# YOCO forward pass: top-k attention, shared key-value dilated attention, two MLPs

A Trainium2 kernel in Tile, and a series of changes to it. Each change is traced through the code, then its result is given.

The matrix products run through `gemm`, `mm3` or `mm_wide`, which work on fp32 operands split into a high and a low float32r part and form three partial products in PSUM. Weights arrive by DMA on the sync queue into `wraw`, the scalar and vector engines split them into `whi` and `wlo` (six pairs of the last product into `xt` slots), and `gemm` keeps its sums in the `acc` tiles of `ps`. The attention code is written as generators: `enqueue` places each one in a queue a fixed number of times, `pump` advances some of them after every `k` of a later `gemm`, and `flush` empties the queue. Transposed activations and attention outputs live in the eight `xt` slots, the residual stream in `h`, and scratch in the tags `b1` to `b4`. Slots are given per tag in the order of first writes, and tracked reads and writes of the tiles order the engines.

## The inputs

The reference program's inputs, by name, type and shape:

~~~text
x: float32 [1, 256, 2048]
a_attn_norm: float32 [1, 2048]
a_w_in: float32 [1, 2048, 4176]
a_w_out: float32 [1, 2048, 2048]
kv_norm: float32 [2048]
w_kv: float32 [2048, 1024]
b_attn_norm: float32 [1, 2048]
b_w_q: float32 [1, 2048, 6144]
b_w_out: float32 [1, 2048, 2048]
mlp_norm: float32 [2, 2048]
w_up: float32 [2, 2048, 8192]
w_down: float32 [2, 8192, 2048]
final_norm: float32 [2048]
~~~

## The kernel

This version passes the check below.

~~~python
from collections import deque
from contextlib import ExitStack
import numpy as np
import concourse.bass as bass
import concourse.tile as tile
from concourse import mybir
from concourse.masks import make_identity
from concourse._compat import with_exitstack
F32 = mybir.dt.float32
F32R = mybir.dt.float32r
AF = mybir.ActivationFunctionType
ALU = mybir.AluOpType
AX = mybir.AxisListType
P = 128
SEQ = 256
NT = SEQ // P
D = 2048
KC = D // P
HD = 128
NH = 16
NKV = 4
REP = NH // NKV
IH = 16
ID = 64
TOPK = 64
DFF = 4 * D
EPS = 1e-6
SCALE = HD ** -0.5
WI_SCALE = (IH ** -0.5) * (ID ** -0.5)
B_GROUPS = ((128, 1), (512, 4), (2048, 16))
NG = len(B_GROUPS)
ROPE_THETA = 500000.0
RH = HD // 4
RI = ID // 4
BIG = 1e30
TAKEN = -3e38
HALF = 512
GW = 1024
SPREAD_A = (15, 14)
SPREAD_B = 15
WARM = 3
CUT_A = 8
CUT_B = 14
Q_W = NH * HD
KV_W = NKV * HD
QI_W = IH * ID
COL_K = Q_W
COL_QI = Q_W + 2 * KV_W
COL_KI = COL_QI + QI_W
NSM = ID + IH
def shape_constants():
    out = []
    for rot in (RH, RI):
        inv = np.float32(ROPE_THETA) ** (-np.arange(0, rot, 2, dtype=np.float32) / np.float32(rot))
        ang = np.arange(SEQ, dtype=np.float32)[:, None] * inv[None, :].astype(np.float32)
        c, s = np.cos(ang), np.sin(ang)
        out += [np.concatenate([c, c], 1), np.concatenate([-s, s], 1)]
    rope = np.concatenate(out, 1).astype(np.float32)
    rope = np.ascontiguousarray(rope.reshape(NT, P, -1).transpose(1, 0, 2))
    t = np.arange(SEQ)
    causal = t[None, :] <= t[:, None]
    cm = np.where(causal, 0.0, BIG).astype(np.float32)
    cm = np.ascontiguousarray(cm.reshape(NT, P, SEQ).transpose(1, 0, 2))
    ms = []
    for b in range(NT):
        q, k = t[b * P:(b + 1) * P, None], t[None, :(b + 1) * P]
        for win, dil in B_GROUPS:
            d = q - k
            ok = (d >= 0) & (d % dil == 0) & (d // dil <= win // dil)
            ms.append(np.where(ok, 0.0, BIG))
    mb = np.ascontiguousarray(np.concatenate(ms, 1).astype(np.float32))
    return rope, cm, mb
@with_exitstack
def yoco_kernel(ctx: ExitStack, tc: tile.TileContext, x, a_w_in, a_w_out, w_kv, b_w_q, b_w_out, w_up, w_down,
                final_norm, c_xt, c_gains, c_rope, c_causal, c_maskb, out):
    nc = tc.nc
    x2, out2 = x[0], out[0]
    const = ctx.enter_context(tc.tile_pool(name="const", bufs=1))
    hpool = ctx.enter_context(tc.tile_pool(name="hpool", bufs=1))
    xtp = ctx.enter_context(tc.tile_pool(name="xtp", bufs=8))
    wp = ctx.enter_context(tc.tile_pool(name="wp", bufs=3))
    keep = ctx.enter_context(tc.tile_pool(name="keep", bufs=1))
    wk = ctx.enter_context(tc.tile_pool(name="wk", bufs=2))
    ps = ctx.enter_context(tc.tile_pool(name="ps", bufs=6, space=bass.MemoryType.PSUM))
    ps2 = ctx.enter_context(tc.tile_pool(name="ps2", bufs=2, space=bass.MemoryType.PSUM))
    def b4(dt=F32):
        return wk.tile([P, 1024], dt, name="b4" + ("r" if dt == F32R else ""), tag="b4", bufs=4)
    def b3(dt=F32):
        return wk.tile([P, 768], dt, name="b3" + ("r" if dt == F32R else ""), tag="b3", bufs=4)
    def b2(dt=F32):
        return wk.tile([P, 512], dt, name="b2" + ("r" if dt == F32R else ""), tag="b2", bufs=10)
    def b1(dt=F32):
        return wk.tile([P, 256], dt, name="b1", tag="b1", bufs=3)
    def small(n, name):
        return wk.tile([P, n], F32, name=name, tag="small", bufs=12)
    def side():
        return ps2.tile([P, HALF], F32, name="side")
    h = [[hpool.tile([P, HALF], F32, name=f"h{t}_{s}") for s in range(4)] for t in range(NT)]
    G_A, G_M0, G_KV, G_B, G_M1 = range(5)
    gT = const.tile([P, 5 * KC], F32, name="gT")
    nc.scalar.dma_start(gT, c_gains)
    ident = const.tile([P, P], F32, name="ident")
    make_identity(nc, ident)
    rope_c = const.tile([P, NT, 2 * RH + 2 * RI], F32, name="rope_c")
    zeros = b2()
    nc.vector.memset(zeros, 0.0)
    idle = side()
    for _ in range(WARM):
        nc.tensor.matmul(idle, zeros[:, :P], zeros, start=True, stop=True)
    queue = deque()
    spread = [0]
    def enqueue(units, over):
        lists = [[g] * n for g, n in units]
        for i in range(max(len(l) for l in lists)):
            queue.extend(l[i] for l in lists if i < len(l))
        spread[0] = over
    def pump():
        n = -(-len(queue) // max(1, spread[0]))
        spread[0] -= 1
        for _ in range(n):
            next(queue.popleft(), None)
    def flush():
        while queue:
            next(queue.popleft(), None)
    def rope(v, heads, half, tok, idx):
        off = 2 * RH if idx else 0
        w = 2 * half
        cc = rope_c[:, tok, off:off + w].unsqueeze(1).to_broadcast([P, heads, w])
        sn = rope_c[:, tok, off + w:off + w + half].unsqueeze(1).to_broadcast([P, heads, half])
        sp = rope_c[:, tok, off + w + half:off + 2 * w].unsqueeze(1).to_broadcast([P, heads, half])
        t = wk.tile([P, 2, heads, w], F32, name="rt", tag="rt", bufs=2)
        nc.vector.tensor_tensor(t[:, 0], v[:, :, :w], cc, op=ALU.mult)
        nc.vector.tensor_tensor(t[:, 1, :, :half], v[:, :, half:w], sn, op=ALU.mult)
        nc.vector.tensor_tensor(t[:, 1, :, half:], v[:, :, :half], sp, op=ALU.mult)
        nc.vector.tensor_tensor(v[:, :, :w], t[:, 0], t[:, 1], op=ALU.add)
    def split(hi, lo, src):
        nc.scalar.copy(hi, src)
        nc.vector.tensor_tensor(lo, src, hi.bitcast(F32), op=ALU.subtract)
    def mm3(o, a_hi, a_lo, b_hi, b_lo, start, stop):
        nc.tensor.matmul(o, a_hi, b_hi, start=start, stop=False)
        nc.tensor.matmul(o, a_hi, b_lo, start=False, stop=False)
        nc.tensor.matmul(o, a_lo, b_hi, start=False, stop=stop)
    def mm_wide(acc, w_hi, w_lo, xk, first, last):
        def both():
            nc.tensor.matmul(acc, w_hi, xk.rearrange("p a t -> p (a t)"), start=first, stop=last)
        if not last:
            both()
        nc.tensor.matmul(acc[:, :SEQ], w_lo, xk[:, 0], start=False, stop=False)
        if last:
            both()
    def sum_halves(acc):
        n = acc.shape[0]
        part, total = b1()[:n], b1()[:n]
        nc.scalar.copy(part, acc[:, SEQ:])
        nc.vector.tensor_tensor(total, acc[:, :SEQ], part, op=ALU.add)
        return total
    def scaled(dst, src, scale, on_act):
        if on_act:
            nc.scalar.activation(dst, src, AF.Copy, scale=scale)
        else:
            nc.vector.tensor_scalar(dst, src, scale, None, op0=ALU.mult)
    def new_xt():
        return xtp.tile([P, 4, 2, SEQ], F32R, name="xt")
    def norm_transpose(c4, which):
        sets = [new_xt() for _ in which]
        for c2 in range(2):
            pt = side().rearrange("p (c t) -> p c t", c=2)
            for j in range(2):
                cc = 2 * c2 + j
                for t in range(NT):
                    nc.tensor.transpose(pt[:, j, t * P:(t + 1) * P], h[t][c4][:, cc * P:(cc + 1) * P], ident)
            for gi, xt in zip(which, sets):
                for j in range(2):
                    cc = 2 * c2 + j
                    g = gT[:, gi * KC + 4 * c4 + cc:gi * KC + 4 * c4 + cc + 1]
                    nc.scalar.activation(xt[:, cc, 0, :], pt[:, j, :], AF.Copy, scale=g)
                    nc.vector.scalar_tensor_tensor(xt[:, cc, 1, :], pt[:, j, :], g, xt[:, cc, 0, :].bitcast(F32),
                                                   op0=ALU.mult, op1=ALU.subtract)
        return sets
    class Stats:
        def __init__(self, parts=4):
            self.ss = wk.tile([P, NT, parts], F32, name="ss", tag=f"ss{parts}", bufs=2 if parts == 4 else 1)
        def add(self, t, s, c0=0, c1=HALF, to=None):
            to = s if to is None else to
            nc.scalar.activation(b2()[:, :c1 - c0], h[t][s][:, c0:c1], AF.Square, accum_out=self.ss[:, t, to:to + 1])
        def mean(self):
            v = wk.tile([P, NT], F32, name="rv", tag="rv", bufs=2)
            nc.vector.tensor_reduce(v, self.ss, axis=AX.X, op=ALU.add)
            nc.vector.tensor_scalar(v, v, 1.0 / D, EPS, op0=ALU.mult, op1=ALU.add)
            return v
        def inv_square(self):
            y = wk.tile([P, NT], F32, name="ri", tag="ri", bufs=2)
            nc.vector.reciprocal(y, self.mean())
            return y
        def inv(self):
            v = self.mean()
            y, u = (wk.tile([P, NT], F32, name=n, tag=n, bufs=2) for n in ("ry", "ru"))
            nc.scalar.activation(u, v, AF.Sqrt)
            nc.vector.reciprocal(y, u)
            nc.vector.tensor_tensor(u, y, y, op=ALU.mult)
            nc.vector.tensor_tensor(u, u, v, op=ALU.mult)
            nc.vector.tensor_scalar(u, u, -0.5, 1.5, op0=ALU.mult, op1=ALU.add)
            nc.vector.tensor_tensor(y, y, u, op=ALU.mult)
            return y
    def stat_of(sets):
        return lambda k, hl, t: sets[k // 4][:, k % 4, hl, t * P:(t + 1) * P]
    def load_w(w, r0, nk, cols, width):
        n = len(cols) * width
        raw = wp.tile([P, 2, GW], F32, name="wraw", bufs=3).rearrange("p a b -> p (a b)")[:, :nk * n]
        raw = raw.rearrange("p (k c) -> p k c", k=nk)
        joined = all(c == cols[0] + i * width for i, c in enumerate(cols))
        for i, c in enumerate(cols[:1] if joined else cols):
            m = n if joined else width
            nc.sync.dma_start(raw[:, :, i * width:i * width + m],
                              w[r0:r0 + nk * P, c:c + m].rearrange("(k p) c -> p k c", p=P))
        return raw
    def gemm(stat, ks, w, row0, cols, evac, width=HALF, before=None, first_raw=None):
        wd = len(cols) * width
        parts = [(a, min(a + HALF, wd)) for a in range(0, wd, HALF)]
        acc = [[ps.tile([P, HALF], F32, name="acc") for _ in parts] for _ in range(NT)]
        for k2 in range(ks[0], ks[-1], 2):
            raw = first_raw if first_raw is not None and k2 == 0 else load_w(w, row0 + k2 * P, 2, cols, width)
            for k in (k2, k2 + 1):
                if before is not None:
                    before(k)
                hi = wp.tile([P, GW], F32R, name="whi")
                lo = wp.tile([P, GW], F32R, name="wlo")
                for c0, c1 in parts if first_raw is not None and k == 0 else [(0, wd)]:
                    split(hi[:, c0:c1], lo[:, c0:c1], raw[:, k - k2, c0:c1])
                first, last = k == ks[0], k == ks[-1]
                for t in range(NT):
                    for a, b in ((0, hi), (0, lo), (1, hi)):
                        for i, (c0, c1) in enumerate(parts):
                            nc.tensor.matmul(acc[t][i][:, :c1 - c0], stat(k, a, t), b[:, c0:c1],
                                             start=first and a == 0 and b is hi, stop=last and a == 1)
                pump()
        for t in range(NT):
            for i, (c0, c1) in enumerate(parts):
                evac(t, i, acc[t][i][:, :c1 - c0])
    def transposed_split(dst, srcs):
        pt = side()
        for j, sr in enumerate(srcs):
            nc.tensor.transpose(pt[:, j * P:(j + 1) * P], sr, ident)
        p3 = pt[:, :len(srcs) * P].rearrange("p (j t) -> p j t", t=P)
        nc.scalar.copy(dst[:, 0], p3)
        nc.vector.tensor_tensor(dst[:, 1], p3, dst[:, 0].bitcast(F32), op=ALU.subtract)
    st = Stats()
    xa = []
    rA = []
    def take_x(c4, pieces=1):
        raw = b4().rearrange("p (c t) -> p c t", c=4)
        n = 4 // pieces
        for i in range(0, 4, n):
            nc.sync.dma_start(raw[:, i:i + n], c_xt[:, 4 * c4 + i:4 * c4 + i + n, :])
        return raw
    def split_x(c4, raw):
        xt = new_xt()
        for cc in range(4):
            g = gT[:, G_A * KC + 4 * c4 + cc:G_A * KC + 4 * c4 + cc + 1]
            nc.scalar.activation(xt[:, cc, 0, :], raw[:, cc], AF.Copy, scale=g)
            nc.vector.scalar_tensor_tensor(xt[:, cc, 1, :], raw[:, cc], g, xt[:, cc, 0, :].bitcast(F32),
                                           op0=ALU.mult, op1=ALU.subtract)
        xa.append(xt)
    def arrive(k):
        c4 = k // 4 + 1
        if k % 4 == 0 and c4 < 4:
            split_x(c4, take_x(c4))
        if k >= 8 and k % 2 == 0:
            s = (k - 8) // 2
            for t in range(NT):
                nc.sync.dma_start(h[t][s], x2[t * P:(t + 1) * P, s * HALF:(s + 1) * HALF])
                st.add(t, s)
    raw_x = take_x(0, 2)
    stat = stat_of(xa)
    cols_qi = (COL_QI, COL_QI + HALF)
    raw_w = wp.tile([P, 2, GW], F32, name="wraw", bufs=3)
    for c in range(2):
        nc.sync.dma_start(raw_w[:, 0, c * HALF:(c + 1) * HALF], a_w_in[0, :P, cols_qi[c]:cols_qi[c] + HALF])
    nc.sync.dma_start(raw_w[:, 1], a_w_in[0, P:2 * P, COL_QI:COL_QI + GW])
    split_x(0, raw_x)
    kiT = keep.tile([P, 2, SEQ], F32R, name="kiT")
    wi = [keep.tile([P, IH], F32, name=f"wi{t}") for t in range(NT)]
    maskA = keep.tile([P, NT, SEQ], F32, name="maskA", tag="layer_mask")
    qiT = [[None, None] for _ in range(NT)]
    qis = {}
    def evac_qi(t, s, acc):
        qis[t, s] = b2()
        if s == 0:
            nc.scalar.copy(qis[t, s], acc)
        else:
            nc.vector.tensor_copy(qis[t, s], acc)
    gemm(stat, range(KC), a_w_in[0], 0, cols_qi, evac_qi, before=arrive, first_raw=raw_w)
    nc.scalar.dma_start(rope_c, c_rope)
    cm = b2().rearrange("p (t k) -> p t k", t=NT)
    nc.scalar.dma_start(cm, c_causal)
    def index_keys():
        raw = wp.tile([P, 2, GW], F32, name="wraw", bufs=3).rearrange("p a b -> p (a b)")[:, :KC * NSM]
        nc.sync.dma_start(raw.rearrange("p (k n) -> p k n", n=NSM),
                          a_w_in[0, :, COL_KI:COL_KI + NSM].rearrange("(k p) c -> p k c", p=P))
        acc = ps.tile([P, HALF], F32, name="acc")[:NSM]
        per = KC // 2
        for k0 in range(0, KC, per):
            hi = wp.tile([P, GW], F32R, name="whi")[:, :per * NSM]
            lo = wp.tile([P, GW], F32R, name="wlo")[:, :per * NSM]
            split(hi, lo, raw[:, k0 * NSM:(k0 + per) * NSM])
            for k in range(k0, k0 + per):
                xk = xa[k // 4][:, k % 4]
                r = slice((k - k0) * NSM, (k - k0 + 1) * NSM)
                mm_wide(acc, hi[:, r], lo[:, r], xk, k == 0, k == KC - 1)
        both = sum_halves(acc)
        pt = side()
        for t in range(NT):
            nc.tensor.transpose(pt[:, t * P:t * P + NSM], both[:, t * P:(t + 1) * P], ident[:NSM, :NSM])
        rstd = st.inv()
        rk = wk.tile([P, NT], F32, name="rk", tag="rk", bufs=2)
        nc.vector.tensor_scalar(rk, rstd, -SCALE, None, op0=ALU.mult)
        rA.extend((rstd, rk))
        kps = side()
        for t in range(NT):
            r = rstd[:, t:t + 1]
            kk = wk.tile([P, P], F32, name="kk", bufs=1)
            src = pt[:, t * P:t * P + NSM]
            nc.scalar.activation(kk[:, :ID], src[:, :ID], AF.Copy, scale=r)
            nc.vector.tensor_scalar(wi[t], src[:, ID:], r, r, op0=ALU.mult, op1=ALU.mult)
            nc.vector.tensor_scalar(wi[t], wi[t], WI_SCALE, None, op0=ALU.mult)
            rope(kk[:, :ID].unsqueeze(1), 1, RI // 2, t, True)
            nc.vector.tensor_copy(kk[:, ID:], kk[:, :ID])
            nc.tensor.transpose(kps[:, t * P:(t + 1) * P], kk, ident)
        split(kiT[:, 0], kiT[:, 1], kps[:, :SEQ])
    index_keys()
    def index_queries(t, s, qi):
        rope(qi.rearrange("p (h d) -> p h d", d=ID), HALF // ID, RI // 2, t, True)
        yield
        q = b4(F32R).rearrange("p (a j t) -> p a j t", a=2, j=4)
        transposed_split(q, [qi[:, j * P:(j + 1) * P] for j in range(4)])
        qiT[t][s] = q
        yield
    def select(t):
        nk = (t + 1) * P
        per = HALF // nk
        isc = b2()[:, :nk]
        nc.vector.tensor_scalar(isc, cm[:, t, :nk], -1.0, None, op0=ALU.mult)
        for p0 in range(0, IH // 2, per):
            sp = [side(), side()]
            for j in range(per):
                for e in range(2):
                    q, pr = qiT[t][(p0 + j) // 4], (p0 + j) % 4
                    r = slice(e * ID, (e + 1) * ID)
                    mm3(sp[e][:, j * nk:(j + 1) * nk], q[r, 0, pr, :], q[r, 1, pr, :], kiT[r, 0, :nk], kiT[r, 1, :nk], True, True)
            for e in range(2):
                rl = b2()
                nc.scalar.activation(rl, sp[e], AF.Relu)
                for j in range(per):
                    hh = 2 * (p0 + j) + e
                    nc.vector.scalar_tensor_tensor(isc, rl[:, j * nk:(j + 1) * nk], wi[t][:, hh:hh + 1], isc,
                                                   op0=ALU.mult, op1=ALU.add)
            yield
        for i in range(TOPK // 8):
            m8 = small(8, "m8")
            nc.vector.max(out=m8, in_=isc)
            nc.vector.match_replace(out=isc, in_to_replace=m8, in_values=isc, imm_value=TAKEN)
            if i % 2 == 1:
                yield
        nc.vector.tensor_scalar(isc, isc, -2e38, BIG, op0=ALU.is_gt, op1=ALU.mult)
        nc.vector.tensor_tensor(maskA[:, t, :nk], isc, cm[:, t, :nk], op=ALU.add)
    def index_all():
        for t in range(NT):
            for s in range(2):
                yield from index_queries(t, s, qis[t, s])
        yield from select(0)
        yield from select(1)
    n_index = 4 * 2 + (2 + 4) + (4 + 4) + 1
    enqueue([(index_all(), n_index)], 20)
    kT = keep.tile([P, 2, NKV, SEQ], F32R, name="kT")
    vv = [keep.tile([P, 2, KV_W], F32R, name=f"vv{t}") for t in range(NT)]
    rkv = []
    def evac_kv(t, s, acc):
        rstd, rk = rkv
        if s == 0:
            kS = b2()
            nc.scalar.activation(kS, acc, AF.Copy, scale=rk[:, t:t + 1])
            rope(kS.rearrange("p (h d) -> p h d", d=HD), NKV, RH // 2, t, False)
            transposed_split(kT[:, :, :, t * P:(t + 1) * P], [kS[:, j * P:(j + 1) * P] for j in range(4)])
        else:
            nc.scalar.activation(vv[t][:, 0], acc, AF.Copy, scale=rstd[:, t:t + 1])
            nc.vector.scalar_tensor_tensor(vv[t][:, 1], acc, rstd[:, t:t + 1], vv[t][:, 0].bitcast(F32),
                                           op0=ALU.mult, op1=ALU.subtract)
    rkv[:] = rA
    gemm(stat, range(KC), a_w_in[0], 0, (COL_K, COL_K + KV_W), evac_kv)
    def values(kvh, t, n, probs, oT):
        pTs = []
        for kb in range(t + 1):
            pT = (b4 if n == 4 else b2)(F32R).rearrange("p (a j t) -> p a j t", a=2, j=n)
            transposed_split(pT, [probs(r, kb) for r in range(n)])
            pTs.append(pT)
            yield
        po = side()[:, :n * P]
        for kb in range(t + 1):
            v = vv[kb][:, :, kvh * HD:(kvh + 1) * HD]
            mm3(po, v[:, 0], v[:, 1], pTs[kb][:, 0].rearrange("p j t -> p (j t)"),
                pTs[kb][:, 1].rearrange("p j t -> p (j t)"), kb == 0, kb == t)
        p3 = po.rearrange("p (j t) -> p j t", j=n)
        o = oT[:, :, :, t * P:(t + 1) * P]
        nc.scalar.copy(o[:, :, 0, :], p3)
        nc.vector.tensor_tensor(o[:, :, 1, :], p3, o[:, :, 0, :].bitcast(F32), op=ALU.subtract)
        yield
    def attend_a(kvh, t, qs, oT):
        rope(qs.rearrange("p (h d) -> p h d", d=HD), REP, RH // 2, t, False)
        yield
        q = b4(F32R).rearrange("p (a j t) -> p a j t", a=2, j=4)
        transposed_split(q, [qs[:, j * P:(j + 1) * P] for j in range(4)])
        yield
        nk = (t + 1) * P
        per = HALF // nk
        nm, den, rd = small(REP, "nm"), small(REP, "den"), small(REP, "rd")
        e = b4()
        for r0 in range(0, REP, per):
            sp = side()
            for r in range(r0, r0 + per):
                o = sp[:, (r - r0) * nk:(r - r0 + 1) * nk]
                mm3(o, q[:, 0, r, :], q[:, 1, r, :], kT[:, 0, kvh, :nk], kT[:, 1, kvh, :nk], True, True)
            for r in range(r0, r0 + per):
                o = sp[:, (r - r0) * nk:(r - r0 + 1) * nk]
                er = e[:, r * nk:(r + 1) * nk]
                nc.vector.tensor_tensor_reduce(er, o, maskA[:, t, :nk], 1.0, 3e38, ALU.add, ALU.min, nm[:, r:r + 1])
                nc.scalar.activation(er, er, AF.Exp, bias=nm[:, r:r + 1], scale=-1.0, accum_out=den[:, r:r + 1])
            yield
        nc.vector.reciprocal(rd, den)
        for r in range(REP):
            er = e[:, r * nk:(r + 1) * nk]
            nc.vector.tensor_scalar(er, er, rd[:, r:r + 1], None, op0=ALU.mult)
        yield
        yield from values(kvh, t, REP, lambda r, kb: e[:, r * nk + kb * P:r * nk + (kb + 1) * P], oT)
    def steps_a(t):
        return 2 + (t + 1) + 1 + (t + 1) + 1
    oTs = []
    for pair in range(2):
        got = {}
        def evac_qa(t, s, acc):
            got[s, t] = b2()
            scaled(got[s, t], acc, rA[0][:, t:t + 1], s == 0)
        gemm(stat, range(KC), a_w_in[0], 0, (pair * GW, pair * GW + HALF), evac_qa)
        flush()
        for s in range(2):
            oTs.append(new_xt())
            enqueue([(attend_a(2 * pair + s, t, got[s, t], oTs[-1]), steps_a(t)) for t in range(NT)], SPREAD_A[pair])
    def residual(stats, n, scale=None):
        def evac(t, s, acc):
            hh = h[t][2 * n + s]
            if scale is None:
                nc.vector.tensor_tensor(hh, acc, hh, op=ALU.add)
            else:
                nc.vector.scalar_tensor_tensor(hh, acc, scale()[:, t:t + 1], hh, op0=ALU.mult, op1=ALU.add)
            if stats is not None:
                stats.add(t, 2 * n + s)
        return evac
    def project(oTs, w, gains_next, cut):
        st = Stats()
        sets = [[] for _ in gains_next]
        stat = stat_of(oTs)
        for n in range(2):
            gemm(stat, range(cut), w, 0, (n * GW, n * GW + HALF), residual(None, n))
        flush()
        for n in range(2):
            gemm(stat, range(cut, KC), w, 0, (n * GW, n * GW + HALF), residual(st, n))
            for c4 in (2 * n, 2 * n + 1):
                for i, xt in enumerate(norm_transpose(c4, gains_next)):
                    sets[i].append(xt)
        return st, sets
    st, (xm,) = project(oTs, a_w_out[0], [G_M0], CUT_A)
    NE = DFF // GW
    def mlp(i, xm, st_in, gains_next, final=None):
        us = {}
        r2 = st_in.inv_square()
        def up(f):
            acc = [ps.tile([P, HALF], F32, name="acc") for _ in range(4)]
            for k4 in range(0, KC, 4):
                raw = load_w(w_up[i], k4 * P, 4, (f * HALF,), HALF)
                for k2 in range(k4, k4 + 4, 2):
                    hi = wp.tile([P, GW], F32R, name="whi").rearrange("p (k c) -> p k c", k=2)
                    lo = wp.tile([P, GW], F32R, name="wlo").rearrange("p (k c) -> p k c", k=2)
                    split(hi, lo, raw[:, k2 - k4:k2 - k4 + 2])
                    for c in range(4):
                        cs = slice(c * P, (c + 1) * P)
                        for k in (k2, k2 + 1):
                            mm_wide(acc[c], hi[:, k - k2, cs], lo[:, k - k2, cs], xm[k // 4][:, k % 4], k == 0, k == KC - 1)
            ut = new_xt()
            for c in range(4):
                s, q = sum_halves(acc[c]), b1()
                nc.vector.scalar_tensor_tensor(q, s, 0.0, s, op0=ALU.max, op1=ALU.mult)
                split(ut[:, c, 0], ut[:, c, 1], q)
            us[f] = ut
        st = Stats()
        sets = [[] for _ in gains_next]
        def down(e):
            last = e == NE - 1
            ustat = stat_of([us.pop(2 * e), us.pop(2 * e + 1)])
            for n in range(2):
                gemm(ustat, range(GW // P), w_down[i], e * GW, (n * GW, n * GW + HALF),
                     residual(st if last else None, n, lambda: r2))
                if last and gains_next:
                    for c4 in (2 * n, 2 * n + 1):
                        for j, xt in enumerate(norm_transpose(c4, gains_next)):
                            sets[j].append(xt)
        for e in range(NE):
            up(2 * e)
            up(2 * e + 1)
            if e:
                down(e - 1)
        if final is None:
            down(NE - 1)
            return st, sets
        final(stat_of([us.pop(2 * NE - 2), us.pop(2 * NE - 1)]), w_down[i], (NE - 1) * GW, r2)
    st, (xkv, xq) = mlp(0, xm, st, [G_KV, G_B])
    mb = keep.tile([P, NG * 3 * P], F32, name="mb", tag="layer_mask")
    nc.scalar.dma_start(mb, c_maskb)
    rB = st.inv()
    rkB = wk.tile([P, NT], F32, name="rk", tag="rk", bufs=2)
    nc.vector.tensor_scalar(rkB, rB, -SCALE, None, op0=ALU.mult)
    rkv[:] = [rB, rkB]
    gemm(stat_of(xkv), range(KC), w_kv, 0, (0, KV_W), evac_kv)
    PAIR = 2
    PW = PAIR * HD
    def attend_b(kvh, t, qs, oT):
        nk = (t + 1) * P
        m = mb[:, :NG * P] if t == 0 else mb[:, NG * P:]
        rope(qs.rearrange("p (h d) -> p h d", d=HD), NG * PAIR, RH // 2, t, False)
        yield
        pn = b2()
        for r in range(PAIR):
            nm = small(4, "nmb")
            e = b3()[:, :NG * nk]
            q = b3(F32R).rearrange("p (a g t) -> p a g t", a=2, g=NG)
            transposed_split(q, [qs[:, (g * PAIR + r) * HD:(g * PAIR + r + 1) * HD] for g in range(NG)])
            yield
            per = HALF // nk
            for g0 in range(0, NG, per):
                gs = range(g0, min(NG, g0 + per))
                sp = side()
                for g in gs:
                    mm3(sp[:, (g - g0) * nk:(g - g0 + 1) * nk], q[:, 0, g, :], q[:, 1, g, :],
                        kT[:, 0, kvh, :nk], kT[:, 1, kvh, :nk], True, True)
                w = len(gs) * nk
                init = 3e38 if g0 == 0 else nm[:, 0:1]
                dst = nm[:, 0:1] if g0 == 0 else nm[:, 1:2]
                nc.vector.tensor_tensor_reduce(e[:, g0 * nk:g0 * nk + w], sp[:, :w], m[:, g0 * nk:g0 * nk + w],
                                               1.0, init, ALU.add, ALU.min, dst)
                yield
            nc.scalar.activation(e, e, AF.Exp, bias=dst, scale=-1.0, accum_out=nm[:, 2:3])
            nc.vector.reciprocal(nm[:, 3:4], nm[:, 2:3])
            pr = pn[:, r * nk:(r + 1) * nk]
            nc.vector.tensor_tensor(pr, e[:, :nk], e[:, nk:2 * nk], op=ALU.add)
            nc.vector.tensor_tensor(pr, pr, e[:, 2 * nk:], op=ALU.add)
            nc.vector.tensor_scalar(pr, pr, nm[:, 3:4], None, op0=ALU.mult)
            yield
        yield from values(kvh, t, PAIR, lambda r, kb: pn[:, r * nk + kb * P:r * nk + (kb + 1) * P], oT)
    def steps_b(t):
        return 1 + PAIR * (2 + t + 1) + (t + 1) + 1
    stat = stat_of(xq)
    oTs = []
    for kvh in range(NKV):
        for pr in range(REP // PAIR):
            qb = {}
            def evac_qb(t, i, acc):
                if i == 0:
                    qb[t] = b4()[:, :NG * PW]
                scaled(qb[t][:, i * HALF:i * HALF + acc.shape[1]], acc, rB[:, t:t + 1], (i + t) % 2 == 0)
            gemm(stat, range(KC), b_w_q[0], 0, [g * Q_W + (kvh * REP + pr * PAIR) * HD for g in range(NG)], evac_qb, width=PW)
            flush()
            if pr == 0:
                oTs.append(new_xt())
            enqueue([(attend_b(kvh, t, qb[t], oTs[-1][:, pr * PAIR:(pr + 1) * PAIR]), steps_b(t)) for t in range(NT)], SPREAD_B)
    st, (xm,) = project(oTs, b_w_out[0], [G_M1], CUT_B)
    fg = [b2() for _ in range(4)]
    for s in range(4):
        nc.scalar.dma_start(fg[s], final_norm[s * HALF:(s + 1) * HALF].partition_broadcast(P))
    def final(ustat, w, row0, r2):
        st = Stats(5)
        add = [residual(None, n, lambda: r2) for n in range(2)]
        gained = set()
        def gain(t, s):
            nc.vector.tensor_tensor(h[t][s], h[t][s], fg[s], op=ALU.mult)
            gained.add((t, s))
        def left(t, s, acc):
            add[0](t, s, acc)
            st.add(t, s)
            gain(t, s)
        gemm(ustat, range(GW // P), w, row0, (0, HALF), left)
        nc.scalar.activation(small(1, "root"), fg[0][:, :1], AF.Sqrt, scale=0.0)
        def finish(t):
            ssum, v, u, y = (small(1, n) for n in ("fs", "fv", "fu", "fy"))
            nc.vector.tensor_reduce(ssum, st.ss[:, t], axis=AX.X, op=ALU.add)
            nc.vector.tensor_scalar(v, ssum, 1.0 / D, EPS, op0=ALU.mult, op1=ALU.add)
            nc.scalar.activation(u, v, AF.Sqrt)
            nc.vector.reciprocal(y, u)
            nc.vector.scalar_tensor_tensor(u, y, v, y, op0=ALU.mult, op1=ALU.mult)
            nc.vector.tensor_scalar(u, u, -0.5, 1.5, op0=ALU.mult, op1=ALU.add)
            nc.vector.tensor_tensor(y, y, u, op=ALU.mult)
            for s in (2, 0, 1, 3):
                if (t, s) not in gained:
                    nc.vector.scalar_tensor_tensor(h[t][s], h[t][s], y, fg[s], op0=ALU.mult, op1=ALU.mult)
                elif s == 0:
                    nc.scalar.activation(h[t][s], h[t][s], AF.Copy, scale=y)
                else:
                    nc.vector.tensor_scalar(h[t][s], h[t][s], y, None, op0=ALU.mult)
                nc.sync.dma_start(out2[t * P:(t + 1) * P, s * HALF:(s + 1) * HALF], h[t][s])
        ws = []
        nk = GW // P
        acc = [[ps.tile([P, HALF], F32, name="acc") for _ in range(2)] for _ in range(NT)]
        def product(t, s, k):
            c = slice(s * HALF, (s + 1) * HALF)
            hi, lo = ws[k]
            mm3(acc[t][s], ustat(k, 0, t), ustat(k, 1, t), hi[:, c], lo[:, c], k == 0, k == nk - 1)
        for k in range(nk):
            if k % 2 == 0:
                raw = load_w(w, row0 + k * P, 2, (GW, GW + HALF), HALF)
            if k < 6:
                both = new_xt().rearrange("p c a t -> p (c a t)")
                ws.append((both[:, :GW], both[:, GW:]))
            else:
                ws.append((wp.tile([P, GW], F32R, name="whi"), wp.tile([P, GW], F32R, name="wlo")))
            split(*ws[k], raw[:, k % 2])
            for s in range(2):
                product(0, s, k)
        for s in range(2):
            add[1](0, s, acc[0][s])
            st.add(0, 2 + s)
        nc.vector.memset(st.ss[:, 0, 4:5], 0.0)
        finish(0)
        for k in range(nk):
            product(1, 0, k)
        add[1](1, 0, acc[1][0])
        st.add(1, 2)
        gain(1, 2)
        for k in range(nk):
            product(1, 1, k)
        for i in range(2):
            c = slice(i * HALF // 2, (i + 1) * HALF // 2)
            nc.vector.scalar_tensor_tensor(h[1][3][:, c], acc[1][1][:, c], r2[:, 1:2], h[1][3][:, c],
                                           op0=ALU.mult, op1=ALU.add)
            st.add(1, 3, c.start, c.stop, 3 + i)
        finish(1)
    mlp(1, xm, st, [], final)
_INS = ['x', 'a_w_in', 'a_w_out', 'w_kv', 'b_w_q', 'b_w_out', 'w_up', 'w_down', 'final_norm']
_OUTS = [((1, SEQ, D), 'float32')]
def laid_out(inputs):
    named = {n: np.ascontiguousarray(inputs[n]) for n in _INS}
    named['xt'] = np.ascontiguousarray(inputs['x'][0].T.reshape(KC, P, SEQ).transpose(1, 0, 2))
    gains = [inputs['a_attn_norm'][0], inputs['mlp_norm'][0], inputs['kv_norm'], inputs['b_attn_norm'][0],
             inputs['mlp_norm'][1]]
    named['gains'] = np.ascontiguousarray(np.stack(gains).reshape(-1, P).T)
    named.update(zip(('c_rope', 'c_causal', 'c_maskb'), shape_constants()))
    return named
def kernel(**inputs):
    import concourse.bacc as _bacc
    import concourse.tile as _tile
    from concourse.bass_utils import run_bass_kernel_spmd as _run
    nc = _bacc.Bacc("TRN2", target_bir_lowering=False, num_devices=1)
    arrays, args = {}, []
    named = laid_out({n: np.asarray(a) for n, a in inputs.items()})
    for name, a in named.items():
        arrays[f"in_{name}_dram"] = a
        args.append(nc.dram_tensor(f"in_{name}_dram", a.shape, mybir.dt.from_np(a.dtype), kind="ExternalInput").ap())
    for i, (shape, dtype) in enumerate(_OUTS):
        args.append(nc.dram_tensor(f"out_{i}_dram", shape, mybir.dt.from_np(np.dtype(dtype)), kind="ExternalOutput").ap())
    with _tile.TileContext(nc) as tc:
        yoco_kernel(tc, *args)
    r = _run(nc, [arrays], core_ids=[0])
    return r.results[0]["out_0_dram"]
~~~

## The check

Each version is built for the chip and then run in the instruction-level simulator with its race detector on. The run must end, and the outputs must be finite and agree with the reference within bounds. A version can fail by a data race (a PSUM bank conflict among them), a semaphore race, a deadlock, NaN or inf, wrong values, a read of memory that it has not written, or a refusal by the build. The simulator fills memory that was never written with NaN and refuses most reads of bytes that still belong to an earlier tile. Tile gives a tile its slot at its first write; tiles of one tag take their slots in the order in which the code first writes them, while other ready work may be reordered; a deadlock over slots is found when the kernel is built.

## Change 1, to the kernel above

~~~diff
--- before.py
+++ after.py
@@ -81,8 +81,8 @@
     wp = ctx.enter_context(tc.tile_pool(name="wp", bufs=3))
     keep = ctx.enter_context(tc.tile_pool(name="keep", bufs=1))
     wk = ctx.enter_context(tc.tile_pool(name="wk", bufs=2))
-    ps = ctx.enter_context(tc.tile_pool(name="ps", bufs=6, space=bass.MemoryType.PSUM))
-    ps2 = ctx.enter_context(tc.tile_pool(name="ps2", bufs=2, space=bass.MemoryType.PSUM))
+    ps = ctx.enter_context(tc.tile_pool(name="ps", bufs=7, space=bass.MemoryType.PSUM))
+    ps2 = ctx.enter_context(tc.tile_pool(name="ps2", bufs=1, space=bass.MemoryType.PSUM))
     def b4(dt=F32):
         return wk.tile([P, 1024], dt, name="b4" + ("r" if dt == F32R else ""), tag="b4", bufs=4)
     def b3(dt=F32):
@@ -178,11 +178,10 @@
                                                    op0=ALU.mult, op1=ALU.subtract)
         return sets
     class Stats:
-        def __init__(self, parts=4):
-            self.ss = wk.tile([P, NT, parts], F32, name="ss", tag=f"ss{parts}", bufs=2 if parts == 4 else 1)
-        def add(self, t, s, c0=0, c1=HALF, to=None):
-            to = s if to is None else to
-            nc.scalar.activation(b2()[:, :c1 - c0], h[t][s][:, c0:c1], AF.Square, accum_out=self.ss[:, t, to:to + 1])
+        def __init__(self):
+            self.ss = wk.tile([P, NT, 4], F32, name="ss", tag="ss", bufs=2)
+        def add(self, t, s):
+            nc.scalar.activation(b2(), h[t][s], AF.Square, accum_out=self.ss[:, t, s:s + 1])
         def mean(self):
             v = wk.tile([P, NT], F32, name="rv", tag="rv", bufs=2)
             nc.vector.tensor_reduce(v, self.ss, axis=AX.X, op=ALU.add)
@@ -492,7 +491,7 @@
             us[f] = ut
         st = Stats()
         sets = [[] for _ in gains_next]
-        def down(e):
+        def down(e, final=None):
             last = e == NE - 1
             ustat = stat_of([us.pop(2 * e), us.pop(2 * e + 1)])
             for n in range(2):
@@ -507,10 +506,8 @@
             up(2 * e + 1)
             if e:
                 down(e - 1)
-        if final is None:
-            down(NE - 1)
-            return st, sets
-        final(stat_of([us.pop(2 * NE - 2), us.pop(2 * NE - 1)]), w_down[i], (NE - 1) * GW, r2)
+        down(NE - 1, final)
+        return st, sets
     st, (xkv, xq) = mlp(0, xm, st, [G_KV, G_B])
     mb = keep.tile([P, NG * 3 * P], F32, name="mb", tag="layer_mask")
     nc.scalar.dma_start(mb, c_maskb)
~~~

The change gives the `ps` pool seven slots and `ps2` one, reduces `Stats` to four fixed parts, and passes `final` into `down` instead of calling it in `mlp`. Two things are to be checked: whether `pt`, `kps` and the single `kk` in `index_keys` can each get a slot when `side()` has one, and whether `final` is still run so that `out2` is written.

`idle` has no use after the `WARM` matmuls, so in `index_keys` `pt` can take the one `side` slot. The loop reads `pt` at `t = 0` and again at `t = 1`. Between those reads stands `nc.tensor.transpose(kps[:, t * P:(t + 1) * P], kk, ident)` of `t = 0`, the first write of `kps`, which is a second `side` tile.

That transpose waits for the slot of `pt`. `pt` is free only after the `t = 1` read in `nc.scalar.activation(kk[:, :ID], src[:, :ID], AF.Copy, scale=r)`. This instruction first writes the second `kk`, whose only slot (`bufs=1`) is held by the first `kk`. The first `kk` is free only after the waiting transpose has read it. One `side` slot and one `kk` slot close the circle.

The second place is a second fault: the body of `down(e, final=None)` never names `final`, so no store to `out2` is issued. The circle is met first, because it stops the build, while an unwritten output shows only in a run.

Verdict: it deadlocks.

Result: the version deadlocked.

~~~text
DeadlockException: Deadlock detected!
Tile kk_541 (needed by I-542, InstActivation from kernel.py::322) is waiting for a slot of tag 'kk' (without tag= or offset=, a tile's tag is its name) of pool 'wk' (bufs=1); all of that tag's slots are held by kk_530.
Tile side_529 (needed by I-540, InstMatmult from kernel.py::327) is waiting for a slot of tag 'side' (without tag= or offset=, a tile's tag is its name) of pool 'ps2' (bufs=1); all of that tag's slots are held by side_513.
Tile acc_1424 (needed by I-1434, InstMatmult from kernel.py::233) is waiting for a slot of tag 'acc' (without tag= or offset=, a tile's tag is its name) of pool 'ps' (bufs=7); all of that tag's slots are held by acc_1117, acc_1118, acc_1119, acc_1120, acc_1423, acc_557, acc_559.
[cut]
~~~

## Change 2, to the kernel above

~~~diff
--- before.py
+++ after.py
@@ -81,8 +81,8 @@
     wp = ctx.enter_context(tc.tile_pool(name="wp", bufs=3))
     keep = ctx.enter_context(tc.tile_pool(name="keep", bufs=1))
     wk = ctx.enter_context(tc.tile_pool(name="wk", bufs=2))
-    ps = ctx.enter_context(tc.tile_pool(name="ps", bufs=6, space=bass.MemoryType.PSUM))
-    ps2 = ctx.enter_context(tc.tile_pool(name="ps2", bufs=2, space=bass.MemoryType.PSUM))
+    ps = ctx.enter_context(tc.tile_pool(name="ps", bufs=7, space=bass.MemoryType.PSUM))
+    ps2 = ctx.enter_context(tc.tile_pool(name="ps2", bufs=1, space=bass.MemoryType.PSUM))
     def b4(dt=F32):
         return wk.tile([P, 1024], dt, name="b4" + ("r" if dt == F32R else ""), tag="b4", bufs=4)
     def b3(dt=F32):
@@ -492,12 +492,14 @@
             us[f] = ut
         st = Stats()
         sets = [[] for _ in gains_next]
-        def down(e):
+        def down(e, final=None):
             last = e == NE - 1
             ustat = stat_of([us.pop(2 * e), us.pop(2 * e + 1)])
             for n in range(2):
-                gemm(ustat, range(GW // P), w_down[i], e * GW, (n * GW, n * GW + HALF),
-                     residual(st if last else None, n, lambda: r2))
+                evac = residual(st if last else None, n, lambda: r2)
+                if final is not None:
+                    evac = final(st, n, evac)
+                gemm(ustat, range(GW // P), w_down[i], e * GW, (n * GW, n * GW + HALF), evac)
                 if last and gains_next:
                     for c4 in (2 * n, 2 * n + 1):
                         for j, xt in enumerate(norm_transpose(c4, gains_next)):
@@ -507,10 +509,8 @@
             up(2 * e + 1)
             if e:
                 down(e - 1)
-        if final is None:
-            down(NE - 1)
-            return st, sets
-        final(stat_of([us.pop(2 * NE - 2), us.pop(2 * NE - 1)]), w_down[i], (NE - 1) * GW, r2)
+        down(NE - 1, final)
+        return st, sets
     st, (xkv, xq) = mlp(0, xm, st, [G_KV, G_B])
     mb = keep.tile([P, NG * 3 * P], F32, name="mb", tag="layer_mask")
     nc.scalar.dma_start(mb, c_maskb)
@@ -574,72 +574,32 @@
     fg = [b2() for _ in range(4)]
     for s in range(4):
         nc.scalar.dma_start(fg[s], final_norm[s * HALF:(s + 1) * HALF].partition_broadcast(P))
-    def final(ustat, w, row0, r2):
-        st = Stats(5)
-        add = [residual(None, n, lambda: r2) for n in range(2)]
-        gained = set()
-        def gain(t, s):
+    def finish(t, st):
+        ssum, v, u, y = (small(1, n) for n in ("fs", "fv", "fu", "fy"))
+        nc.vector.tensor_reduce(ssum, st.ss[:, t], axis=AX.X, op=ALU.add)
+        nc.vector.tensor_scalar(v, ssum, 1.0 / D, EPS, op0=ALU.mult, op1=ALU.add)
+        nc.scalar.activation(u, v, AF.Sqrt)
+        nc.vector.reciprocal(y, u)
+        nc.vector.scalar_tensor_tensor(u, y, v, y, op0=ALU.mult, op1=ALU.mult)
+        nc.vector.tensor_scalar(u, u, -0.5, 1.5, op0=ALU.mult, op1=ALU.add)
+        nc.vector.tensor_tensor(y, y, u, op=ALU.mult)
+        for s in (2, 0, 3, 1):
+            if s < 2:
+                nc.scalar.activation(h[t][s], h[t][s], AF.Copy, scale=y)
+            else:
+                nc.vector.scalar_tensor_tensor(h[t][s], h[t][s], y, fg[s], op0=ALU.mult, op1=ALU.mult)
+            nc.sync.dma_start(out2[t * P:(t + 1) * P, s * HALF:(s + 1) * HALF], h[t][s])
+    def final(st, n, evac):
+        def first(t, s, acc):
+            evac(t, s, acc)
             nc.vector.tensor_tensor(h[t][s], h[t][s], fg[s], op=ALU.mult)
-            gained.add((t, s))
-        def left(t, s, acc):
-            add[0](t, s, acc)
-            st.add(t, s)
-            gain(t, s)
-        gemm(ustat, range(GW // P), w, row0, (0, HALF), left)
-        nc.scalar.activation(small(1, "root"), fg[0][:, :1], AF.Sqrt, scale=0.0)
-        def finish(t):
-            ssum, v, u, y = (small(1, n) for n in ("fs", "fv", "fu", "fy"))
-            nc.vector.tensor_reduce(ssum, st.ss[:, t], axis=AX.X, op=ALU.add)
-            nc.vector.tensor_scalar(v, ssum, 1.0 / D, EPS, op0=ALU.mult, op1=ALU.add)
-            nc.scalar.activation(u, v, AF.Sqrt)
-            nc.vector.reciprocal(y, u)
-            nc.vector.scalar_tensor_tensor(u, y, v, y, op0=ALU.mult, op1=ALU.mult)
-            nc.vector.tensor_scalar(u, u, -0.5, 1.5, op0=ALU.mult, op1=ALU.add)
-            nc.vector.tensor_tensor(y, y, u, op=ALU.mult)
-            for s in (2, 0, 1, 3):
-                if (t, s) not in gained:
-                    nc.vector.scalar_tensor_tensor(h[t][s], h[t][s], y, fg[s], op0=ALU.mult, op1=ALU.mult)
-                elif s == 0:
-                    nc.scalar.activation(h[t][s], h[t][s], AF.Copy, scale=y)
-                else:
-                    nc.vector.tensor_scalar(h[t][s], h[t][s], y, None, op0=ALU.mult)
-                nc.sync.dma_start(out2[t * P:(t + 1) * P, s * HALF:(s + 1) * HALF], h[t][s])
-        ws = []
-        nk = GW // P
-        acc = [[ps.tile([P, HALF], F32, name="acc") for _ in range(2)] for _ in range(NT)]
-        def product(t, s, k):
-            c = slice(s * HALF, (s + 1) * HALF)
-            hi, lo = ws[k]
-            mm3(acc[t][s], ustat(k, 0, t), ustat(k, 1, t), hi[:, c], lo[:, c], k == 0, k == nk - 1)
-        for k in range(nk):
-            if k % 2 == 0:
-                raw = load_w(w, row0 + k * P, 2, (GW, GW + HALF), HALF)
-            if k < 6:
-                both = new_xt().rearrange("p c a t -> p (c a t)")
-                ws.append((both[:, :GW], both[:, GW:]))
-            else:
-                ws.append((wp.tile([P, GW], F32R, name="whi"), wp.tile([P, GW], F32R, name="wlo")))
-            split(*ws[k], raw[:, k % 2])
-            for s in range(2):
-                product(0, s, k)
-        for s in range(2):
-            add[1](0, s, acc[0][s])
-            st.add(0, 2 + s)
-        nc.vector.memset(st.ss[:, 0, 4:5], 0.0)
-        finish(0)
-        for k in range(nk):
-            product(1, 0, k)
-        add[1](1, 0, acc[1][0])
-        st.add(1, 2)
-        gain(1, 2)
-        for k in range(nk):
-            product(1, 1, k)
-        for i in range(2):
-            c = slice(i * HALF // 2, (i + 1) * HALF // 2)
-            nc.vector.scalar_tensor_tensor(h[1][3][:, c], acc[1][1][:, c], r2[:, 1:2], h[1][3][:, c],
-                                           op0=ALU.mult, op1=ALU.add)
-            st.add(1, 3, c.start, c.stop, 3 + i)
-        finish(1)
+            if (t, s) == (NT - 1, 1):
+                nc.scalar.activation(small(1, "warm"), fg[0][:, :1], AF.Sqrt, scale=0.0)
+        def second(t, s, acc):
+            evac(t, s, acc)
+            if s == 1:
+                finish(t, st)
+        return second if n else first
     mlp(1, xm, st, [], final)
 _INS = ['x', 'a_w_in', 'a_w_out', 'w_kv', 'b_w_q', 'b_w_out', 'w_up', 'w_down', 'final_norm']
 _OUTS = [((1, SEQ, D), 'float32')]
~~~

The change moves one PSUM slot from `ps2` to `ps` and rewrites the closing product as an ordinary `gemm` in `down`, with `final` wrapping its evacuation and `finish` storing rows. Two things are to be checked: whether every part of `st.ss[:, t]` is written before `finish` reduces it, and whether `pt`, `kps` and `kk` in `index_keys` can all obtain slots with one `side` buffer.

`gemm` calls `evac` with `t` outer and the column half inner. At `n = 0`, `first` runs `residual`, whose `stats.add(t, 2 * n + s)` writes parts 0 and 1 for both values of `t`. At `n = 1`, `second` writes parts 2 and 3 of one `t`, and `finish(t, st)` follows only at `s == 1`. `Stats()` has four parts, so every column of `st.ss[:, t]` is written before `nc.vector.tensor_reduce(ssum, st.ss[:, t], axis=AX.X, op=ALU.add)`. This place holds.

In `index_keys`, `side` now has one slot and `kk` has `bufs=1`. `pt` holds the `side` slot, and its reads are spread over both trips of the loop. Trip 0 fills the first `kk` and ends in the transpose that first writes `kps`, so it needs the slot of `pt`. Trip 1 contains the last reads of `pt`, and one of them writes a new `kk`. The transpose waits for `pt`, `pt` for trip 1, trip 1 for the `kk` slot, and that slot for the transpose. No order of the work satisfies all four.

Verdict: it deadlocks.

Result: the version deadlocked.

~~~text
DeadlockException: Deadlock detected!
Tile kk_541 (needed by I-542, InstActivation from kernel.py::323) is waiting for a slot of tag 'kk' (without tag= or offset=, a tile's tag is its name) of pool 'wk' (bufs=1); all of that tag's slots are held by kk_530.
Tile side_529 (needed by I-540, InstMatmult from kernel.py::328) is waiting for a slot of tag 'side' (without tag= or offset=, a tile's tag is its name) of pool 'ps2' (bufs=1); all of that tag's slots are held by side_513.
Tile acc_1424 (needed by I-1434, InstMatmult from kernel.py::234) is waiting for a slot of tag 'acc' (without tag= or offset=, a tile's tag is its name) of pool 'ps' (bufs=7); all of that tag's slots are held by acc_1117, acc_1118, acc_1119, acc_1120, acc_1423, acc_557, acc_559.
[cut]
~~~

## Change 3, to the kernel above

~~~diff
--- before.py
+++ after.py
@@ -533,10 +533,23 @@
             q = b3(F32R).rearrange("p (a g t) -> p a g t", a=2, g=NG)
             transposed_split(q, [qs[:, (g * PAIR + r) * HD:(g * PAIR + r + 1) * HD] for g in range(NG)])
             yield
-            per = HALF // nk
+            per = 2
             for g0 in range(0, NG, per):
                 gs = range(g0, min(NG, g0 + per))
                 sp = side()
+                if t == 0:
+                    for g in gs:
+                        o = sp[:, (g - g0) * 2 * P:(g - g0 + 1) * 2 * P]
+                        nc.tensor.matmul(o, q[:, 0, g, :], kT[:, :, kvh, :P], start=True, stop=False)
+                        nc.tensor.matmul(o[:, :P], q[:, 1, g, :], kT[:, 0, kvh, :P], start=False, stop=True)
+                    s3 = sp.rearrange("p (g a k) -> p g a k", a=2, k=P)[:, :len(gs)]
+                    e3 = e[:, g0 * P:(g0 + len(gs)) * P].rearrange("p (g k) -> p g k", k=P)
+                    nc.vector.tensor_tensor(e3, s3[:, :, 0], m[:, g0 * P:(g0 + len(gs)) * P].rearrange("p (g k) -> p g k", k=P), op=ALU.add)
+                    init = 3e38 if g0 == 0 else nm[:, 0:1]
+                    dst = nm[:, 0:1] if g0 == 0 else nm[:, 1:2]
+                    nc.vector.tensor_tensor_reduce(e3, e3, s3[:, :, 1], 1.0, init, ALU.add, ALU.min, dst)
+                    yield
+                    continue
                 for g in gs:
                     mm3(sp[:, (g - g0) * nk:(g - g0 + 1) * nk], q[:, 0, g, :], q[:, 1, g, :],
                         kT[:, 0, kvh, :nk], kT[:, 1, kvh, :nk], True, True)
@@ -555,7 +568,7 @@
             yield
         yield from values(kvh, t, PAIR, lambda r, kb: pn[:, r * nk + kb * P:r * nk + (kb + 1) * P], oT)
     def steps_b(t):
-        return 1 + PAIR * (2 + t + 1) + (t + 1) + 1
+        return 1 + PAIR * (2 + 2) + (t + 1) + 1
     stat = stat_of(xq)
     oTs = []
     for kvh in range(NKV):
~~~

The change makes `attend_b` take two groups per step and, for `t == 0`, multiplies the high part of `q` by both halves of `kT` in one matmul, summing the two column blocks on the vector engine. Two things are to be checked: whether the blocks of `sp` hold all three partial products after each `start=True`, and whether `steps_b` equals the number of yields of `attend_b` for each `t`.

For `t == 0` a group owns 256 columns of `sp`, so two groups fill its 512. The `start=True` matmul against `kT[:, :, kvh, :P]` puts high×high in the first 128 columns of `o` and high×low in the other 128. The next matmul adds low×high to `o[:, :P]`. The second group's `start=True` clears the written-bits of the whole bank but no data, as the Trainium skill's PSUM page states, and the first group has finished its add by then. The vector engine adds `s3[:, :, 0]` and then `s3[:, :, 1]` into `e3`, one PSUM input each, so the minimum is taken over all three products.

`NG` is 3, so `range(0, NG, 2)` has two steps for either `t`. `attend_b` yields once after `rope`, four times per `r`, `t + 1` times for `pT` and once after writing `oT`: 11 and 12. `steps_b` gives 1 + 2·4 + (t + 1) + 1, also 11 and 12. The last `next` therefore passes the write of `oT`.

Verdict: it passes the check.

Result: the version passed the check.

## Change 4, on top of change 3

~~~diff
--- before.py
+++ after.py
@@ -39,6 +39,8 @@
 SPREAD_A = (15, 14)
 SPREAD_B = 15
 WARM = 3
+X0 = 2
+ARRIVE = 2
 CUT_A = 8
 CUT_B = 14
 Q_W = NH * HD
@@ -88,7 +90,7 @@
     def b3(dt=F32):
         return wk.tile([P, 768], dt, name="b3" + ("r" if dt == F32R else ""), tag="b3", bufs=4)
     def b2(dt=F32):
-        return wk.tile([P, 512], dt, name="b2" + ("r" if dt == F32R else ""), tag="b2", bufs=10)
+        return wk.tile([P, 512], dt, name="b2" + ("r" if dt == F32R else ""), tag="b2", bufs=8)
     def b1(dt=F32):
         return wk.tile([P, 256], dt, name="b1", tag="b1", bufs=3)
     def small(n, name):
@@ -223,7 +225,7 @@
             for k in (k2, k2 + 1):
                 if before is not None:
                     before(k)
-                hi = wp.tile([P, GW], F32R, name="whi")
+                hi = wp.tile([P, GW], F32R, name="whi", bufs=4)
                 lo = wp.tile([P, GW], F32R, name="wlo")
                 for c0, c1 in parts if first_raw is not None and k == 0 else [(0, wd)]:
                     split(hi[:, c0:c1], lo[:, c0:c1], raw[:, k - k2, c0:c1])
@@ -247,12 +249,10 @@
     st = Stats()
     xa = []
     rA = []
-    def take_x(c4, pieces=1):
-        raw = b4().rearrange("p (c t) -> p c t", c=4)
-        n = 4 // pieces
-        for i in range(0, 4, n):
-            nc.sync.dma_start(raw[:, i:i + n], c_xt[:, 4 * c4 + i:4 * c4 + i + n, :])
-        return raw
+    def take_x(c4, raw, i0=0, i1=4):
+        nc.sync.dma_start(raw[:, i0:i1], c_xt[:, 4 * c4 + i0:4 * c4 + i1, :])
+    def raw_xt():
+        return b4().rearrange("p (c t) -> p c t", c=4)
     def split_x(c4, raw):
         xt = new_xt()
         for cc in range(4):
@@ -263,19 +263,23 @@
         xa.append(xt)
     def arrive(k):
         c4 = k // 4 + 1
-        if k % 4 == 0 and c4 < 4:
-            split_x(c4, take_x(c4))
+        if k % 4 == ARRIVE and c4 < 4:
+            raw = raw_xt()
+            take_x(c4, raw)
+            split_x(c4, raw)
         if k >= 8 and k % 2 == 0:
             s = (k - 8) // 2
             for t in range(NT):
                 nc.sync.dma_start(h[t][s], x2[t * P:(t + 1) * P, s * HALF:(s + 1) * HALF])
                 st.add(t, s)
-    raw_x = take_x(0, 2)
+    raw_x = raw_xt()
+    take_x(0, raw_x, 0, X0)
     stat = stat_of(xa)
     cols_qi = (COL_QI, COL_QI + HALF)
     raw_w = wp.tile([P, 2, GW], F32, name="wraw", bufs=3)
     for c in range(2):
         nc.sync.dma_start(raw_w[:, 0, c * HALF:(c + 1) * HALF], a_w_in[0, :P, cols_qi[c]:cols_qi[c] + HALF])
+    take_x(0, raw_x, X0, 4)
     nc.sync.dma_start(raw_w[:, 1], a_w_in[0, P:2 * P, COL_QI:COL_QI + GW])
     split_x(0, raw_x)
     kiT = keep.tile([P, 2, SEQ], F32R, name="kiT")
@@ -300,7 +304,7 @@
         acc = ps.tile([P, HALF], F32, name="acc")[:NSM]
         per = KC // 2
         for k0 in range(0, KC, per):
-            hi = wp.tile([P, GW], F32R, name="whi")[:, :per * NSM]
+            hi = wp.tile([P, GW], F32R, name="whi", bufs=4)[:, :per * NSM]
             lo = wp.tile([P, GW], F32R, name="wlo")[:, :per * NSM]
             split(hi, lo, raw[:, k0 * NSM:(k0 + per) * NSM])
             for k in range(k0, k0 + per):
@@ -533,7 +537,7 @@
             q = b3(F32R).rearrange("p (a g t) -> p a g t", a=2, g=NG)
             transposed_split(q, [qs[:, (g * PAIR + r) * HD:(g * PAIR + r + 1) * HD] for g in range(NG)])
             yield
-            per = 2
+            per = HALF // nk
             for g0 in range(0, NG, per):
                 gs = range(g0, min(NG, g0 + per))
                 sp = side()
@@ -631,7 +635,7 @@
                 both = new_xt().rearrange("p c a t -> p (c a t)")
                 ws.append((both[:, :GW], both[:, GW:]))
             else:
-                ws.append((wp.tile([P, GW], F32R, name="whi"), wp.tile([P, GW], F32R, name="wlo")))
+                ws.append((wp.tile([P, GW], F32R, name="whi", bufs=4), wp.tile([P, GW], F32R, name="wlo")))
             split(*ws[k], raw[:, k % 2])
             for s in range(2):
                 product(0, s, k)
~~~

The change reorders the first `c_xt` loads, shifts `arrive`, cuts `b2` to eight slots, requests four `whi` buffers in several places, and sets `per` in `attend_b` to `HALF // nk`. Two things are to be checked: whether all requests for `whi`, including that in `up`, agree on its slot count, and whether every slice `o` in the `t == 0` branch lies within `sp`.

`gemm`, `index_keys` and the last product in `final` ask for `whi` with `bufs=4`. `up` still has `hi = wp.tile([P, GW], F32R, name="whi")`, without a count, and so takes the default of its pool, `bufs=3`. None of these lines gives `tag=`, so each tile goes by its name and all four lines address one tag of `wp`. One tag is one set of slots, whose size cannot be both 4 and 3. In code order `gemm` and `index_keys` state 4 first; then `mlp(0, xm, st, [G_KV, G_B])` calls `up(0)`, and its request contradicts the count. The build stops at that line.

The second place holds a second fault. At `t == 0`, `nk` is 128 and `per` is 512 // 128 = 4, so `gs` is `range(0, 3)`. For `g = 2`, `o` is `sp[:, 512:768]`, outside the 512 columns of `sp`. The `attend_b` generators are created only after `mlp(0, ...)` returns, so the conflict over `whi` is met first.

Verdict: the build refuses it.

Result: the version was refused by the build.

~~~text
AssertionError: In a pool, same tags must have the same bufs, align_bytes and offset, but bufs 3 != 4 or align_bytes 32 != 32 or offset None != None for whi
  line 684, in kernel: yoco_kernel(tc, *args)
  line 518, in yoco_kernel: st, (xkv, xq) = mlp(0, xm, st, [G_KV, G_B])
  line 510, in mlp: up(2 * e)
  line 484, in up: hi = wp.tile([P, GW], F32R, name="whi").rearrange("p (k c) -> p k c", k=2)
~~~

## Change 5, on top of change 3

~~~diff
--- before.py
+++ after.py
@@ -39,6 +39,8 @@
 SPREAD_A = (15, 14)
 SPREAD_B = 15
 WARM = 3
+X0 = 2
+ARRIVE = 2
 CUT_A = 8
 CUT_B = 14
 Q_W = NH * HD
@@ -88,7 +90,7 @@
     def b3(dt=F32):
         return wk.tile([P, 768], dt, name="b3" + ("r" if dt == F32R else ""), tag="b3", bufs=4)
     def b2(dt=F32):
-        return wk.tile([P, 512], dt, name="b2" + ("r" if dt == F32R else ""), tag="b2", bufs=10)
+        return wk.tile([P, 512], dt, name="b2" + ("r" if dt == F32R else ""), tag="b2", bufs=8)
     def b1(dt=F32):
         return wk.tile([P, 256], dt, name="b1", tag="b1", bufs=3)
     def small(n, name):
@@ -223,7 +225,7 @@
             for k in (k2, k2 + 1):
                 if before is not None:
                     before(k)
-                hi = wp.tile([P, GW], F32R, name="whi")
+                hi = wp.tile([P, GW], F32R, name="whi", bufs=4)
                 lo = wp.tile([P, GW], F32R, name="wlo")
                 for c0, c1 in parts if first_raw is not None and k == 0 else [(0, wd)]:
                     split(hi[:, c0:c1], lo[:, c0:c1], raw[:, k - k2, c0:c1])
@@ -247,12 +249,10 @@
     st = Stats()
     xa = []
     rA = []
-    def take_x(c4, pieces=1):
-        raw = b4().rearrange("p (c t) -> p c t", c=4)
-        n = 4 // pieces
-        for i in range(0, 4, n):
-            nc.sync.dma_start(raw[:, i:i + n], c_xt[:, 4 * c4 + i:4 * c4 + i + n, :])
-        return raw
+    def take_x(c4, raw, i0=0, i1=4):
+        nc.sync.dma_start(raw[:, i0:i1], c_xt[:, 4 * c4 + i0:4 * c4 + i1, :])
+    def raw_xt():
+        return b4().rearrange("p (c t) -> p c t", c=4)
     def split_x(c4, raw):
         xt = new_xt()
         for cc in range(4):
@@ -263,19 +263,23 @@
         xa.append(xt)
     def arrive(k):
         c4 = k // 4 + 1
-        if k % 4 == 0 and c4 < 4:
-            split_x(c4, take_x(c4))
+        if k % 4 == ARRIVE and c4 < 4:
+            raw = raw_xt()
+            take_x(c4, raw)
+            split_x(c4, raw)
         if k >= 8 and k % 2 == 0:
             s = (k - 8) // 2
             for t in range(NT):
                 nc.sync.dma_start(h[t][s], x2[t * P:(t + 1) * P, s * HALF:(s + 1) * HALF])
                 st.add(t, s)
-    raw_x = take_x(0, 2)
+    raw_x = raw_xt()
+    take_x(0, raw_x, 0, X0)
     stat = stat_of(xa)
     cols_qi = (COL_QI, COL_QI + HALF)
     raw_w = wp.tile([P, 2, GW], F32, name="wraw", bufs=3)
     for c in range(2):
         nc.sync.dma_start(raw_w[:, 0, c * HALF:(c + 1) * HALF], a_w_in[0, :P, cols_qi[c]:cols_qi[c] + HALF])
+    take_x(0, raw_x, X0, 4)
     nc.sync.dma_start(raw_w[:, 1], a_w_in[0, P:2 * P, COL_QI:COL_QI + GW])
     split_x(0, raw_x)
     kiT = keep.tile([P, 2, SEQ], F32R, name="kiT")
@@ -300,7 +304,7 @@
         acc = ps.tile([P, HALF], F32, name="acc")[:NSM]
         per = KC // 2
         for k0 in range(0, KC, per):
-            hi = wp.tile([P, GW], F32R, name="whi")[:, :per * NSM]
+            hi = wp.tile([P, GW], F32R, name="whi", bufs=4)[:, :per * NSM]
             lo = wp.tile([P, GW], F32R, name="wlo")[:, :per * NSM]
             split(hi, lo, raw[:, k0 * NSM:(k0 + per) * NSM])
             for k in range(k0, k0 + per):
@@ -477,7 +481,7 @@
             for k4 in range(0, KC, 4):
                 raw = load_w(w_up[i], k4 * P, 4, (f * HALF,), HALF)
                 for k2 in range(k4, k4 + 4, 2):
-                    hi = wp.tile([P, GW], F32R, name="whi").rearrange("p (k c) -> p k c", k=2)
+                    hi = wp.tile([P, GW], F32R, name="whi", bufs=4).rearrange("p (k c) -> p k c", k=2)
                     lo = wp.tile([P, GW], F32R, name="wlo").rearrange("p (k c) -> p k c", k=2)
                     split(hi, lo, raw[:, k2 - k4:k2 - k4 + 2])
                     for c in range(4):
@@ -631,7 +635,7 @@
                 both = new_xt().rearrange("p c a t -> p (c a t)")
                 ws.append((both[:, :GW], both[:, GW:]))
             else:
-                ws.append((wp.tile([P, GW], F32R, name="whi"), wp.tile([P, GW], F32R, name="wlo")))
+                ws.append((wp.tile([P, GW], F32R, name="whi", bufs=4), wp.tile([P, GW], F32R, name="wlo")))
             split(*ws[k], raw[:, k % 2])
             for s in range(2):
                 product(0, s, k)
~~~

The change reorders the first `c_xt` loads, moves later `x` arrivals to `k % 4 == ARRIVE`, cuts `b2` to eight slots, and requests four buffers at every `whi` tile. Two things are to be checked: whether each set in `xa` is appended before `stat` first indexes it, and whether eight `b2` slots cover the tiles alive together, such as `qis`, `cm`, `isc` and `rl`.

`split_x(0, raw_x)` follows both `take_x(0, raw_x, ...)` calls, which fill chunks 0–1 and 2–3. `arrive` runs ahead of the matmuls of its `k` and appends at `k` = 2, 6 and 10. `stat` indexes `sets[k // 4]` and needs entries 1, 2 and 3 from `k` = 4, 8 and 12, so each is present two trips early.

`evac_qi` writes four `qis`, and `cm` makes five `b2` tiles alive. `select` starts after every `index_queries` has read its `qis`, leaving `cm`, `isc` and one `rl`; `kS` later joins `cm` and `isc`. Each `got` set is four, and the first is read before the second is written. `attend_b` holds two `pn` and three `pT` across both `t`; the end holds four `fg` and one `Square` scratch. The most is five, so in code order every first write finds one of eight slots.

All four `whi` requests now state 4. The added slot is 4,096 bytes per partition, and two fewer `b2` slots return 4,096.

Verdict: it passes the check.

Result: the version passed the check.

## Change 6, to the kernel above

~~~diff
--- before.py
+++ after.py
@@ -88,7 +88,7 @@
     def b3(dt=F32):
         return wk.tile([P, 768], dt, name="b3" + ("r" if dt == F32R else ""), tag="b3", bufs=4)
     def b2(dt=F32):
-        return wk.tile([P, 512], dt, name="b2" + ("r" if dt == F32R else ""), tag="b2", bufs=10)
+        return wk.tile([P, 512], dt, name="b2" + ("r" if dt == F32R else ""), tag="b2", bufs=8)
     def b1(dt=F32):
         return wk.tile([P, 256], dt, name="b1", tag="b1", bufs=3)
     def small(n, name):
~~~

The change lowers the slot count of the `b2` tag from ten to eight and leaves all its users as they are. Two things are to be checked: whether `qis`, `cm`, `isc`, `rl` and `kS` can always obtain slots in the order of their first writes, and whether `evac_qa` finds slots for the second pair's `got` tiles given when `attend_a` releases the first pair's.

`evac_qi` writes four `qis` and the DMA fills `cm`: five `b2` tiles alive. `index_all` runs every `index_queries` before `select(0)`, so the `qis` have had their last read when `isc` is first written. `select` then holds `cm`, `isc` and one `rl`, as each `rl` is consumed before the next. The key-value `gemm` pumps 19 of 23 queued steps, so `evac_kv` meets `cm` and one `isc` beside its `kS`. Slots go out in code order, so a first write is stuck only if eight earlier tiles have uses after it; here the most alive is five.

`evac_qa` writes four `got` tiles per pair. The first pair queues 2 · (6 + 8) = 28 steps with spread 15. `pump` takes two in 13 calls and one in two more, so all are issued within 15 of the 16 calls before the second `evac_qa`. Four tiles are alive there. Later, `attend_b` holds at most two `pn` and three `pT`, and the end four `fg` and one scratch tile.

Verdict: it passes the check.

Result: the version passed the check.

## Change 7, to the kernel above

~~~diff
--- before.py
+++ after.py
@@ -533,7 +533,7 @@
             q = b3(F32R).rearrange("p (a g t) -> p a g t", a=2, g=NG)
             transposed_split(q, [qs[:, (g * PAIR + r) * HD:(g * PAIR + r + 1) * HD] for g in range(NG)])
             yield
-            per = HALF // nk
+            per = 2
             for g0 in range(0, NG, per):
                 gs = range(g0, min(NG, g0 + per))
                 sp = side()
~~~

The change fixes `per` in `attend_b` at two groups per step in place of `HALF // nk`. Two things are to be checked: whether the running minimum passed through `nm[:, 0:1]` and `dst` covers all `NG` groups when `Exp` reads it, and whether the counts from `steps_b` let `pump` and `flush` carry each generator through the write of `oT` in `values`.

With `NG` 3 the loop over `g0` has two steps, 0 and 2. The first starts from `3e38` and writes `nm[:, 0:1]`; the second starts from `nm[:, 0:1]` and writes `nm[:, 1:2]`, which is `dst` when `Exp` reads it. The minimum covers all three groups, so this place holds.

At `t = 0`, `attend_b` yields once after `rope`, four times for each of two `r`, and twice in `values`: 11. `steps_b(0)` is 1 + 2·3 + 1 + 1 = 9, and `pump` and `flush` call `next` only for these queued entries. The ninth call stops at the yield that ends `r = 1`, so `pT` and the write of `oT` are never issued. At `t = 1` both counts are 12, so columns 128–255 of each `oT` are written.

`project` reads columns 0–127 through `stat(k, a, t)`. `xkv` and `xq` had filled all eight `xt` slots, so these bytes still belong to an earlier tile. A chip would multiply that stale data.

Verdict: it reads memory that it has not written, or goes out of bounds.

Result: the version read memory that it had not written, or went out of bounds.

~~~text
RuntimeError: Attempt to read data for sbuf tensor xt_9221 (id: 1387) accessed memory that's potentially conflicting with
  - xt_8336 (line 163, id: 1264)
~~~
